# Transformer layer with forget-gate attention, S5 mixing, paged decode and squared-ReLU feed-forward

A Trainium2 kernel in Tile, and a series of changes to it. Each change is traced through the code, then its result is given.

The kernel normalises 1,056 token rows, projects them with matrices split into high and low float32r parts, and runs forget-gate attention, an S5 state-space mixer, paged sample attention, a sigmoid gate and a squared-ReLU feed-forward stage. TensorE accumulates in PSUM banks, ScalarE and VectorE evacuate and split, GpSimd forms sums, and the sync queue issues most DMAs. The feed-forward stage uses a seven-product block scheme: 16 trips in pool `up` write squared activations to `gd`, then `psD` products accumulate into four `pacc` tiles. Pools open and close in turn, so later pools take the bytes of closed ones. Semaphores generated from tile accesses order all engines, and a tile gets its slot at its first write.

## The inputs

The reference program's inputs, by name, type and shape:

~~~text
x_prompt: float32 [1, 1024, 1024]
x_sample: float32 [8, 4, 1024]
cache_k: float32 [1, 40, 128, 8, 64]
cache_v: float32 [1, 40, 128, 8, 64]
cache_logf: float32 [1, 40, 128, 8]
state_re: float32 [1, 8, 32, 64]
state_im: float32 [1, 8, 32, 64]
page_table: int32 [8, 4]
p_prompt: float32 [1, 1, 1024, 256]
p_sample: float32 [1, 8, 4, 256]
ln_in_g: float32 [1024]
ln_in_b: float32 [1024]
w_in: float32 [1, 1024, 2056]
b_f: float32 [1, 8]
lam_re: float32 [1, 32, 64]
lam_im: float32 [1, 32, 64]
log_dt: float32 [1, 32]
b_re: float32 [1, 32, 64, 16]
b_im: float32 [1, 32, 64, 16]
c_re: float32 [1, 32, 16, 64]
c_im: float32 [1, 32, 16, 64]
d_skip: float32 [1, 32, 16]
w_glu: float32 [1, 512, 512]
b_glu: float32 [1, 512]
w_out: float32 [1, 1024, 1024]
ln1_g: float32 [1, 1024]
ln1_b: float32 [1, 1024]
w_up: float32 [1, 1024, 4096]
w_down: float32 [1, 4096, 1024]
w_pe: float32 [1, 256, 1024]
w_pg: float32 [1, 1024, 1024]
b_pg: float32 [1, 1024]
ln2_g: float32 [1, 1024]
ln2_b: float32 [1, 1024]
~~~

## The kernel

This version passes the check below. Parts that the changes do not touch are left out, as marked.

~~~python
from contextlib import ExitStack
import numpy as np
import concourse.bass as bass
import concourse.tile as tile
from concourse import mybir
F32 = mybir.dt.float32
F32R = mybir.dt.float32r
I32 = mybir.dt.int32
U32 = mybir.dt.uint32
AF = mybir.ActivationFunctionType
ALU = mybir.AluOpType
AX = mybir.AxisListType
PSUM = bass.MemoryType.PSUM
DRAM = bass.MemoryType.DRAM
D = 1024
T = 1024
NS = 32
NT = T + NS
KD = D // 128
CH = NT // 3
HN = NT // 2
PC = NT // 4
H = 8
HD = 64
AW = 512
L = 8
NC = T // L
CB = NC + 8
NG = 32
GH = 16
FF = 4096
ALPHA = float(2.0 ** 0.25)
EPS = 1e-5
NEG = -1e30
TWO_PI = 6.283185307179586
MAGIC = 12582912.0
# ... lines 37 to 60 left out
def fox_s5_step(tc, a, o):
    nc = tc.nc
    V, S, G, PE, SY = nc.vector, nc.scalar, nc.gpsimd, nc.tensor, nc.sync
    ctx = ExitStack()
    def pool(name, bufs=1, stack=ctx, side="left", space=None):
        if space is DRAM:
            return stack.enter_context(tc.tile_pool(name=name, bufs=bufs, space=space))
        kw = {} if space is None else {"space": space}
        return stack.enter_context(tc.tile_pool(name=name, bufs=bufs, side=side, reuse_waits="tile", **kw))
    def tt(e, out, x, y, op):
        e.tensor_tensor(out, x, y, op=op)
    def ts(e, out, x, s1, op0, s2=None, op1=None):
        if op1 is None:
            e.tensor_scalar(out, x, s1, None, op0=op0)
        else:
            e.tensor_scalar(out, x, s1, s2, op0=op0, op1=op1)
    def stt(out, x, s, y, op0, op1):
        V.scalar_tensor_tensor(out=out, in0=x, scalar=s, in1=y, op0=op0, op1=op1)
    def f(x):
        return x.bitcast(F32)
    MUL, ADD, SUB, MAX, MIN = ALU.mult, ALU.add, ALU.subtract, ALU.max, ALU.min
# ... lines 82 to 85 left out
    def psum(name, **bufs):
        if cur:
            cur["ctx"].close()
        cur["ctx"] = ExitStack()
        cur["pool"] = pool(name, stack=cur["ctx"], space=PSUM)
        cur["bufs"] = bufs
    def bank2(name, tag="w"):
        return cur["pool"].tile([128, 2, 512], F32, tag=tag, name=name, bufs=cur["bufs"][tag])
    def bank(name="x", tag="b"):
        return cur["pool"].tile([128, 512], F32, tag=tag, name=name, bufs=cur["bufs"][tag])
    psum("psA", w=2, b=2, f=2)
    cst = cp.tile([128, OM], F32, name="cst")
    ident = cst[:, IDENT:IDENT + 128]
    hd = dp.tile([NT, D], F32, name="hd")
    qd = dp.tile([2, AW, NT], F32, name="qd")
    kkd = dp.tile([2, AW, NT], F32, name="kkd")
    vd = dp.tile([NT, AW], F32, name="vd")
    mixd = dp.tile([D, NT], F32, name="mixd")
    ud = dp.tile([4, 128, L * CB], F32, name="ud")
    yd = dp.tile([4, 128, L * CB], F32, name="yd")
    kd = dp.tile([NG, GH, 128], F32, name="kd")
    rld = dp.tile([H, T], F32, name="rld")
    mxd = dp.tile([H, 2, 8, 128], F32, name="mxd")
    cad = dp.tile([H, 10, T], F32, name="cad")
    pfd = dp.tile([8, H, 512], F32, name="pfd")
    lfd = dp.tile([8, H, 4], F32, name="lfd")
    w_in = a["w_in"][0]
    tiles = [(i * 128, 128) for i in range(8)] + [(T, NS)]
    mh = cp.tile([128, 1], F32, name="mh")
    V.memset(mh, -0.5)
    def tok_rows(prompt, sample, t0, r):
        return prompt[t0:t0 + r] if t0 < T else sample
    x_p, x_s = a["x_prompt"][0], a["x_sample"].rearrange("b t d -> (b t) d")
    def col128(vec, n, name, p=cp):
        t = p.tile([128, n], F32, name=name)
        SY.dma_start(out=t, in_=vec.rearrange("(k p) -> p k", p=128))
        return t
    def bcast(vec, name, p):
        t = p.tile([128, D], F32, name=name)
        SY.dma_start(out=t, in_=vec.rearrange("(o d) -> o d", o=1).broadcast_to([128, D]))
        return t
    def load_w(ap, nk=8, hi_eng=None):
        raw = wp.tile([128, nk, 128], F32, tag="raw", name="raw", bufs=2)
        SY.dma_start(out=raw, in_=ap.rearrange("(k p) c -> p k c", p=128))
        hi = wp.tile([128, nk, 128], F32R, tag="whi", name="whi", bufs=2)
        lo = wp.tile([128, nk, 128], F32R, tag="wlo", name="wlo", bufs=2)
        S.copy(hi, raw)
        tt(V, lo, raw, f(hi), SUB)
        return hi, lo
    def mm3(outs, w, x, nk):
        whi, wlo = w
        xhi, xlo = x
        for out, c0, n in outs:
            for k in range(nk):
                for i, (wt, xt) in enumerate(((whi, xhi), (whi, xlo), (wlo, xhi))):
                    PE.matmul(out, lhsT=wt[:, k], rhs=xt[:, k, c0:c0 + n],
                              start=(k == 0 and i == 0), stop=(k == nk - 1 and i == 2))
    def dense(w, x, nk, n=CH, last=CH):
        p2, p1 = bank2("mm2"), bank("mm1")
        mm3([(p2[:, 0, :n], 0, n), (p2[:, 1, :n], n, n), (p1[:, :last], 2 * n, last)], w, x, nk)
        return p2[:, :, :n], p1[:, :last]
    def ln_norm(p, halves, r):
        st = p.tile([128, 2, 6], F32, tag="lnst", name="st", bufs=3)
        for j, x in enumerate(halves):
            V.bn_stats(out=st[:r, j, :], in_=x)
        mv = p.tile([128, 2], F32, tag="lnmv", name="mv", bufs=3)
        V.bn_aggr(out=mv[:r], in_=st[:r])
        rs = p.tile([128, 1], F32, tag="lnrs", name="rs", bufs=3)
        ts(V, rs[:r], mv[:r, 1:2], EPS, ADD)
        tt(G, rs[:r], rs[:r], mh[:r], ALU.pow)
        nb = p.tile([128, 1], F32, tag="lnnb", name="nb", bufs=3)
        stt(nb[:r], mv[:r, 0:1], -1.0, rs[:r], MUL, MUL)
        return nb, rs
    hctx = ExitStack()
    hp = pool("hT", stack=hctx)
    hhi = hp.tile([128, KD, NT], F32R, name="hhi")
    hlo = hp.tile([128, KD, NT], F32R, name="hlo")
    with ExitStack() as st0:
        lp = pool("ln0", stack=st0, side="right")
        def load_x(i):
            t0, r = tiles[i]
            xt = lp.tile([128, D], F32, tag="x", name="xt", bufs=3)
            SY.dma_start(out=xt[:r], in_=tok_rows(x_p, x_s, t0, r))
            return xt
# ... lines 170 to 173 left out
        wvh = lp.tile([128, KD, AW], F32R, name="wvh")
        wvl = lp.tile([128, KD, AW], F32R, name="wvl")
        for k in range(0, KD, 2):
            raw = wp.tile([128, 2, AW], F32, tag="raw", name="rawv", bufs=2)
# ... lines 178 to 182 left out
        for i, (t0, r) in enumerate(tiles):
            xt = xts[i] if i < 3 else load_x(i)
            nb, rs = ln_norm(lp, [xt[:r, :512], xt[:r, 512:]], r)
            ht = lp.tile([128, D], F32, tag="h", name="ht", bufs=2)
# ... lines 187 to 200 left out
            vs = lp.tile([128, AW], F32, tag="v", name="vs", bufs=2)
# ... lines 202 to 213 left out
    with ExitStack() as st1:
# ... lines 215 to 217 left out
        def bc(x, shape, *axes):
            for ax in axes:
                x = x.unsqueeze(ax)
            return x.broadcast_to(shape)
        def small(name):
            return sc.tile([128, NG], F32, name=name)
        def flip(name="xps"):
            return bank(name, "f")
        lamt = sc.tile([64, 2, 64], F32, name="lamt")
# ... lines 227 to 231 left out
        lam = sc.tile([128, 2, NG], F32, name="lam")
# ... lines 233 to 236 left out
        def exp_acc(x, name):
            n, r, q = small(name + "n"), small(name + "r"), small(name + "q")
            ni = sc.tile([128, NG], I32, name=name + "i")
# ... lines 240 to 258 left out
        def wrap(x, name):
            n, r = small(name + "n"), small(name + "r")
            ts(V, n, x, 1.0 / TWO_PI, MUL, MAGIC, ADD)
            ts(V, n, n, MAGIC, SUB)
            stt(r, n, -C1, x, MUL, ADD)
            stt(r, n, -C2, r, MUL, ADD)
            stt(r, n, -C3, r, MUL, ADD)
            ts(V, r, r, 3.1415925, MIN, -3.1415925, MAX)
            return r
        hpi = sc.tile([128, 1], F32, name="hpi")
# ... lines 269 to 279 left out
        pr = sc.tile([128, 9, NG], F32, name="pr")
        pi = sc.tile([128, 9, NG], F32, name="pi")
# ... lines 282 to 285 left out
        ta = sc.tile([128, 4, NG], F32, name="ta")
# ... lines 287 to 311 left out
        bbr, bbi = (sc.tile(sh, F32, name=n) for n in ("bbr", "bbi"))
        bri = ep.tile([128, 2, NG, GH], F32, tag="e", name="bri")
        bre, bim = bri[:, 0], bri[:, 1]
        tc1 = ep.tile(sh, F32, tag="kt", name="tc1", bufs=1)
# ... lines 316 to 324 left out
        p1, p2 = (sc.tile([128, 9, NG], F32, name=n) for n in ("p1", "p2"))
        q1, q2 = (sc.tile([128, L, NG], F32, name=n) for n in ("q1", "q2"))
# ... lines 327 to 336 left out
        crr, cii = (sc.tile([128, NG, GH], F32, name=n) for n in ("crr", "cii"))
        for dst, nm in ((crr, "c_re"), (cii, "c_im")):
            ct = ep.tile([128, 4, 2, HD], F32, tag="e", name="ct")
# ... lines 340 to 345 left out
        h0 = sc.tile([128, 8, NG], F32, name="h0")
        h0w = sc.tile([128, 8, NG], F32, name="h0w")
        for dst, order in ((h0, ("state_re", "state_im")), (h0w, ("state_im", "state_re"))):
            t = ep.tile([128, 2, 2, HD], F32, tag="e", name="h0t")
# ... lines 350 to 355 left out
        fs = sc.tile([128, 8, NG], F32, name="fs")
        a4 = sc.tile([128, 2, NG], F32, name="a4")
# ... lines 358 to 364 left out
        hlast = sc.tile([128, NG], F32, name="hlast")
# ... lines 366 to 372 left out
        fr, fh, fl_ = (sc.tile([128, 16], F32, name=n) for n in ("fr", "fh_", "fl_"))
        fhr = sc.tile([128, 16], F32R, name="fhr")
        m8p = sc.tile([128, 16], F32, name="m8p")
# ... lines 376 to 384 left out
        def tables(m):
            tcos = sp.tile(sh, F32, tag="tcos", name="tcos")
            tsin = sp.tile(sh, F32, tag="tsin", name="tsin")
            q = slice(4 * m, 4 * m + 4)
            t1, t2 = (sp.tile(sh, F32, tag=n, name=n) for n in ("ra", "rb"))
            tt(V, t1, bc(fh[:, q], sh, 2), bc(iota, sh, 1), MUL)
            tt(V, t2, bc(fl_[:, q], sh, 2), bc(iota, sh, 1), MUL)
            n = sp.tile(sh, F32, tag="rc", name="rn")
# ... lines 393 to 402 left out
        dsk = sc.tile([128, 8], F32, name="dsk")
# ... lines 404 to 407 left out
        def operators(m):
            gs = slice(8 * m, 8 * m + 8)
            def outer(x, y, n):
                xb = x[:, gs].unsqueeze(2).broadcast_to([128, 8, n, GH])
                yb = y[:, :, gs].rearrange("p j g -> p g j").unsqueeze(3).broadcast_to([128, 8, n, GH])
                return xb, yb
            pt_ = sp.tile([128, 8, 9, GH], F32, tag="pts", name="pts", bufs=2)
            tmp = sp.tile([128, 8, 9, GH], F32, tag="cat", name="cat", bufs=1)
# ... lines 416 to 419 left out
            ab = sp.tile([128, 8, L, GH], F32, tag="ab", name="ab", bufs=1)
            abt = sp.tile([128, 8, L, GH], F32, tag="cat", name="abt", bufs=1)
# ... lines 422 to 424 left out
            q_ = sp.tile([128, 8, 128], F32, tag="qt", name="qt", bufs=2)
# ... lines 426 to 431 left out
            bs = sp.tile([128, 8, 32], F32, tag="bs", name="bs")
# ... lines 433 to 442 left out
            ks = sp.tile([128, 2, 128], F32, tag="ks", name="ks", bufs=1)
# ... lines 444 to 449 left out
            tp = sp.tile([128, 8, 128], F32, tag="toep", name="toep", bufs=2)
# ... lines 451 to 455 left out
        def chunks(w):
            for c in range(3):
                ps = bank("mmc", ptag[0])[:, :CH]
                mm3([(ps, c * CH, CH)], w, (hhi, hlo), KD)
                yield c, ps
        u_t = {}
        def project_u(m):
            w = load_w(w_in[:, 3 * AW + H + 128 * m:3 * AW + H + 128 * (m + 1)])
            us = sp.tile([128, L, CB], F32, tag="us", name="us", bufs=1)
# ... lines 465 to 473 left out
            ut = sp.tile([128, 8, CB], F32, tag="ut", name="ut", bufs=2)
# ... lines 475 to 478 left out
        def mixer(m):
            ut, q_, pt_, tp = u_t.pop(m), qt.pop(m), pts.pop(m), toep.pop(m)
            q4 = slice(4 * m, 4 * m + 4)
            xs = sp.tile([128, 4, 2, CB], F32, tag="xs", name="xs")
# ... lines 483 to 494 left out
            xa, xb, ra, rb = (sp.tile(sh, F32, tag=n, name=n) for n in ("xa", "xb", "ra", "rb"))
# ... lines 496 to 501 left out
            rm = sp.tile(sh, F32, tag="rc", name="rm")
# ... lines 503 to 509 left out
            hs = sp.tile([128, 4, 2, NC + 1], F32, tag="hs", name="hs")
            G.memset(hs[:, :, :, 0:1], 0.0)
            ha, hb = (sp.tile(sh, F32, tag=n, name=n) for n in ("ra", "rb"))
            ra, rb = (sp.tile(sh, F32, tag=n, name=n) for n in ("rc", "rd"))
# ... lines 514 to 525 left out
            yg = sp.tile([128, 8, CB], F32, tag="us", name="yg")
# ... lines 527 to 546 left out
        if True:
            rawf = sp.tile([128, KD, H], F32, tag="ra", name="rawf")
            SY.dma_start(out=rawf, in_=w_in[:, 3 * AW:3 * AW + H].rearrange("(k p) c -> p k c", p=128))
            wf = sp.tile([128, KD, 40], F32R, tag="xs", name="wf")
# ... lines 551 to 553 left out
            bf = sc.tile([8, 1], F32, name="bf")
            SY.dma_start(out=bf, in_=a["b_f"].rearrange("o h -> h o"))
            fx = ep.tile([8, 3, CH], F32, tag="e", name="fx")
# ... lines 557 to 568 left out
            A, B, C, Dd = (sp.tile([128, 72], F32, tag=t, name=n) for n, t in
# ... lines 570 to 585 left out
            lf = ep.tile([8, NT], F32, tag="e", name="lf")
# ... lines 587 to 597 left out
            one = sp.tile([8, T], F32, tag="qt", name="one", bufs=2)
            G.memset(one, 1.0)
            c_ = ep.tile([8, T], F32, tag="e", name="csum")
            V.tensor_tensor_scan(out=c_, data0=one, data1=lf[:, 0:T], initial=0.0, op0=MUL, op1=ADD)
            cx = ep.tile([128, T], F32R, tag="e", name="cx")
# ... lines 603 to 609 left out
        ks_t = cp.tile([128, 4, NS], F32, name="kst")
        qs_t = cp.tile([128, 4, NS], F32, name="qst")
        def project_k(m):
            w = load_w(w_in[:, AW + 128 * m:AW + 128 * (m + 1)])
            ke = ep.tile([128, NT], F32, tag="e", name="ke")
            for c, ps in chunks(w):
                cs_ = slice(c * CH, (c + 1) * CH)
                kh = ep.tile([128, CH], F32R, tag="eh", name="kh")
                kl = ep.tile([128, CH], F32R, tag="el", name="kl")
# ... lines 619 to 625 left out
            for u in range(3):
                kt = ep.tile([128, 4, 128], F32, tag="kt", name="kt", bufs=1)
# ... lines 628 to 638 left out
        def project_q(m):
            w = load_w(w_in[:, 128 * m:128 * (m + 1)])
            for c, ps in chunks(w):
                cs_ = slice(c * CH, (c + 1) * CH)
                qh = ep.tile([128, CH], F32R, tag="eh", name="qh")
                ql = ep.tile([128, CH], F32R, tag="el", name="ql")
                S.mul(qh, ps, -0.125)
                stt(ql, ps, -0.125, f(qh), MUL, SUB)
                SY.dma_start(out=qd[0, 128 * m:128 * m + 128, cs_], in_=f(qh))
                SY.dma_start(out=qd[1, 128 * m:128 * m + 128, cs_], in_=f(ql))
            tt(G, qs_t[:, m], f(qh[:, CH - NS:CH]), f(ql[:, CH - NS:CH]), ADD)
# ... lines 650 to 660 left out
        so = sc.tile([128, 3, 128], F32, name="so")
# ... lines 662 to 676 left out
    msk = ap_.tile([128, 512], F32, name="msk", bufs=1)
    G.memset(msk[:, 0:384], 0.0)
    G.tensor_copy(msk[:, 384:512], cst[:, TRI:TRI + 128])
    lsum = ap_.tile([128, H, 12], F32, name="lsum", bufs=1)
    def maxima(h):
        hs_ = slice(h * 64, h * 64 + 64)
        qa = aq_.tile([128, T], F32R, tag="qa", name="qa", bufs=3)
        qb = aq_.tile([128, T], F32R, tag="qb", name="qb", bufs=3)
        ka = aq_.tile([128, T], F32R, tag="ka", name="ka", bufs=3)
        kb = aq_.tile([128, T], F32R, tag="kb", name="kb", bufs=3)
# ... lines 687 to 694 left out
        nm = ap_.tile([128, 8], F32, tag="nm", name="nm")
        for i in range(8):
            W = 128 * (i + 1)
# ... lines 698 to 700 left out
            if nb == 2:
                nm1 = ap_.tile([128, 1], F32, tag="nm1", name="nm1")
            for c in range(nb):
# ... lines 704 to 710 left out
                else:
                    V.tensor_tensor_reduce(out=ps, in0=ps, in1=msk[:, 512 - n:512], scale=1.0,
                                           scalar=nm1 if c else -3.0 * NEG, op0=ADD, op1=MIN, accum_out=nm[:, i:i + 1])
            for c, ps in enumerate(ss):
                S.activation(out=ps, in_=ps, func=AF.Exp, scale=-1.0, bias=nm[:, i:i + 1],
# ... lines 716 to 719 left out
        mx = ap_.tile([8, 2, 128], F32R, tag="mx", name="mx")
# ... lines 721 to 725 left out
    def values(h):
        hs_ = slice(h * 64, h * 64 + 64)
        qa, qb, ka, kb = at.pop(h)
        vr = aq_.tile([128, 8, HD], F32, tag="vr", name="vr")
        SY.dma_start(out=vr, in_=vd[0:T].rearrange("(i p) c -> p i c", p=128)[:, :, hs_])
        vv = aq_.tile([128, 8, 2, HD], F32R, tag="vv", name="vv")
# ... lines 732 to 734 left out
        for j in range(8):
            q0 = 128 * j
            ps_ = {}
            for u, (lo, hi) in enumerate(((q0, 512), (max(q0, 512), T))):
# ... lines 739 to 746 left out
                pe = ap_.tile([128, 512], F32, tag="pe", name="pe", bufs=4)[:, 0:n]
                S.activation(out=pe, in_=ps, func=AF.Exp, scale=-1.0)
                ph = ap_.tile([128, 512], F32R, tag="ph", name="ph", bufs=4)[:, 0:n]
                V.tensor_copy(ph, pe)
                pl = ap_.tile([128, 512], F32R, tag="pl", name="pl", bufs=4)[:, 0:n]
                tt(G, pl, pe, f(ph), SUB)
                ps_[u] = (ph, pl)
            for u, (lo, hi) in enumerate(((q0, 512), (max(q0, 512), T))):
# ... lines 755 to 761 left out
                if j == last:
                    ol = ap_.tile([64, 512], F32, tag="ol", name="ol", bufs=1)
                    S.copy(ol, po[u][64:128])
                    oh = ap_.tile([64, 512], F32, tag="oh", name="oh")
# ... lines 766 to 770 left out
    def steps(n):
        for _ in range(n):
            next(ahead, None)
# ... lines 774 to 777 left out
    for h in range(H):
        for j, _ in enumerate(values(h)):
            steps(2 if j == 7 else 1)
    rl = ap_.tile([128, H, 8], F32, name="rl", bufs=1)
    tt(V, lsum[:, :, 4:8], lsum[:, :, 4:8], lsum[:, :, 8:12], ADD)
# ... lines 783 to 785 left out
    rlt = ap_.tile([64, 128], F32, name="rlt", bufs=1)
# ... lines 787 to 789 left out
    with ExitStack() as st1:
        bp = pool("smp", 2, stack=st1)
        om_c = bp.tile([128, 512], F32, name="om_c", bufs=1)
        SY.dma_start(out=om_c, in_=a["consts"][:, OM:END])
        pt32 = a["page_table"].rearrange("b p -> (b p)").bitcast(I32).rearrange("(n w) -> n w", w=2)[:, 0:1]
        idx = bp.tile([32, 1], I32, name="idx", bufs=1)
        SY.dma_start(out=idx, in_=pt32)
        idr = bp.tile([1, 32], I32, name="idr", bufs=1)
        SY.dma_start(out=idr, in_=pt32.rearrange("n w -> w n"))
        pf = bp.tile([32, 128, H], F32, name="pf", bufs=1)
# ... lines 800 to 802 left out
        pfh = bp.tile([32, H, 128], F32, name="pfh", bufs=1)
# ... lines 804 to 806 left out
        c_ = bp.tile([64, 516], F32, name="c_", bufs=1)
        SY.dma_start(out=c_[:, 0:512], in_=pfd.rearrange("b h t -> (b h) t"))
        SY.dma_start(out=c_[:, 512:516], in_=lfd.rearrange("b h t -> (b h) t"))
        on = bp.tile([64, 516], F32, name="on", bufs=1)
        G.memset(on, 1.0)
        cc = bp.tile([64, 516], F32, name="cc", bufs=1)
        V.tensor_tensor_scan(out=cc, data0=on, data1=c_, initial=0.0, op0=MUL, op1=ADD)
        nc_ = bp.tile([64, 516], F32, name="nc_", bufs=1)
        ts(V, nc_, cc, -1.0, MUL)
        qbd = bp.tile([128, 8, 4, 32], F32, name="qbd", bufs=1)
# ... lines 817 to 820 left out
        vsm = bp.tile([NS, AW], F32, name="vsm", bufs=1)
        SY.dma_start(out=vsm, in_=vd[T:NT])
        oT = bp.tile([128, 4, NS], F32, name="oT", bufs=1)
        for half in range(2):
            sel = cst[0:64, SEL + half * 128:SEL + half * 128 + 128]
            kTs = []
            for b4 in range(4):
                b = half * 4 + b4
                kT = bp.tile([128, 4, 4, 128], F32, tag="kT", name="kT", bufs=4)
                for g in range(4):
                    kp = bp.tile([128, AW], F32, tag="kp", name="kp", bufs=3)
# ... lines 832 to 837 left out
                    if g % 2:
                        V.tensor_copy(kT[:, :, g], t)
                    else:
                        S.copy(kT[:, :, g], t)
                kTs.append(kT)
            ps = bank("ssm", "f")
            PE.matmul(ps, lhsT=sel, rhs=nc_[:, 0:512], start=True, stop=False, skip_group_check=True)
            for hp_ in range(4):
                for b4 in range(4):
                    PE.matmul(ps[b4 * 32:b4 * 32 + 32], lhsT=qbd[:, half * 4 + b4, hp_],
                              rhs=kTs[b4][:, hp_].rearrange("p g c -> p (g c)"), start=False,
                              stop=(hp_ == 3 and b4 == 3), tile_position=(0, b4 * 32), skip_group_check=True)
            pn = bank("ssn", "f")[:, 0:8]
            PE.matmul(pn[:, 4:8], lhsT=sel, rhs=cc[:, 512:516], start=True, stop=False, skip_group_check=True)
            PE.matmul(pn[:, 0:4], lhsT=sel, rhs=nc_[:, 512:516], start=False, stop=False, skip_group_check=True)
            for b4 in range(4):
                rows = slice(b4 * 32, b4 * 32 + 32)
                b = half * 4 + b4
                for hp_ in range(4):
                    last = hp_ == 3 and b4 == 3
                    PE.matmul(pn[rows, 0:4], lhsT=qbd[:, b, hp_], rhs=ks_t[:, hp_, 4 * b:4 * b + 4], start=False,
                              stop=last, tile_position=(0, b4 * 32), skip_group_check=True)
            cq = bp.tile([128, 4], F32, tag="cq", name="cq")
            tt(V, cq, pn[:, 4:8], cst[:, QM:QM + 4], MUL)
            cq1 = bp.tile([128, 1], F32, tag="cq1", name="cq1")
            V.tensor_reduce(out=cq1, in_=cq, axis=AX.X, op=ADD)
            p = bp.tile([128, 516], F32, tag="p", name="p")
            ts(V, p[:, 0:512], ps, cq1, ADD)
            stt(p[:, 512:516], pn[:, 0:4], cq1, cst[:, NM:NM + 4], ADD, ADD)
            nm = bp.tile([128, 1], F32, tag="nm", name="nm")
            V.tensor_reduce(out=nm, in_=p, axis=AX.X, op=MAX, negate=True)
            ll = bp.tile([128, 1], F32, tag="ll", name="ll")
# ... lines 870 to 872 left out
            pT = bp.tile([128, 4, 128], F32, tag="pT", name="pT", bufs=1)
# ... lines 874 to 877 left out
            pe = bp.tile([128, 8, 4], F32, tag="pe", name="pe")
# ... lines 879 to 882 left out
            pnT = bp.tile([32, 128], F32, tag="pnT", name="pnT")
            S.copy(pnT, t[0:32, 0:128])
            po = bank("po", "f")
            for g in range(5):
                for b4 in range(4):
# ... lines 888 to 892 left out
                    vp = bp.tile([128, AW], F32, tag="vp", name="vp", bufs=4)
# ... lines 894 to 899 left out
            om = bp.tile([128, AW], F32, tag="om", name="om", bufs=1)
# ... lines 901 to 907 left out
    with ExitStack() as st1:
        gp = pool("glu", stack=st1)
        NB = L * CB
        yh = gp.tile([128, 4, NB], F32R, name="yh")
        yl = gp.tile([128, 4, NB], F32R, name="yl")
        for m in range(4):
            yf = gp.tile([128, NB], F32, tag="yf", name="yf", bufs=2)
# ... lines 915 to 917 left out
        for m in range(4):
            w = load_w(a["w_glu"][0][:, 128 * m:128 * m + 128], nk=4)
            sg = gp.tile([128, NB], F32, tag="sg", name="sg", bufs=2)
# ... lines 921 to 925 left out
            yf = gp.tile([128, NB], F32, tag="yf", name="yf2", bufs=2)
            SY.dma_start(out=yf, in_=yd[m])
            mo = gp.tile([128, NT], F32, tag="mo", name="mo")
# ... lines 929 to 934 left out
    ed = dp.tile([D, NT], F32, name="ed")
    with ExitStack() as st2:
        pp = pool("ple", stack=st2, side="right")
        peh = pp.tile([128, 2, NT], F32R, name="peh")
        pel = pp.tile([128, 2, NT], F32R, name="pel")
        for i, (t0, r) in enumerate(tiles):
            pt_ = pp.tile([128, 256], F32, tag="p", name="pt", bufs=3)
# ... lines 942 to 948 left out
        for m in range(8):
            w = load_w(a["w_pe"][0][:, 128 * m:128 * m + 128], nk=2)
            em = pp.tile([128, NT], F32, tag="em", name="em", bufs=2)
            for c in range(3):
                ps = bank("mmpe", "s")[:, :CH]
                mm3([(ps, c * CH, CH)], w, (peh, pel), 2)
                S.copy(em[:, c * CH:(c + 1) * CH], ps)
            SY.dma_start(out=ed[128 * m:128 * m + 128], in_=em)
    mixv = mixd.rearrange("(k p) t -> p k t", p=128)
    dv = "p (c n) -> p c n"
# ... lines 959 to 964 left out
    for kh, th in ((1, 0), (1, 1), (0, 0), (0, 1)):
        p = h1b if (kh, th) == (0, 1) else h1p
        ub[kh, th] = [p.tile([128, 4, HN], F32R, name=f"u{n}{kh}{th}") for n in "hl"]
    with ExitStack() as st1:
        wop = pool("wo", stack=st1, side="right")
        op = pool("out", 2, stack=st1)
        woh = wop.tile([128, KD, D], F32R, name="woh")
        wol = wop.tile([128, KD, D], F32R, name="wol")
        for k in range(KD):
            raw = op.tile([128, D], F32, tag="rawo", name="rawo")
# ... lines 975 to 978 left out
        def finish():
            z, t0, r = pend.pop(0)
            u_ = op.tile([128, KD, 128], F32, tag="u", name="u", bufs=1)
            for c in range(2):
# ... lines 983 to 985 left out
                for k in range(4):
                    j = 4 * c + k
                    S.activation(out=u_[:, j, :r], in_=pt_[:, k, :r], func=AF.Identity,
                                 scale=g1[:, j:j + 1], bias=b1[:, j:j + 1])
            for kh in range(2):
                for th, lo, hi in ((0, t0, min(t0 + r, HN)), (1, max(t0, HN), t0 + r)):
                    if lo < hi:
                        x = u_[:, 4 * kh:4 * kh + 4, lo - t0:hi - t0]
                        uh, ul = (z[:, :, lo - HN * th:hi - HN * th] for z in ub[kh, th])
                        V.tensor_copy(uh, x)
                        tt(V, ul, x, f(uh), SUB)
        for i, (t0, r) in enumerate(tiles):
            ht = op.tile([128, D], F32, tag="ht", name="ht")
            SY.dma_start(out=ht[:r], in_=hd[t0:t0 + r])
            pss = [bank("pso") for c in range(2)]
            for k0 in (0, 4):
                mx = op.tile([128, 4, 128], F32, tag="mx", name="mx")
                SY.dma_start(out=mx[:, :, :r], in_=mixv[:, k0:k0 + 4, t0:t0 + r])
                if k0 == 0 and t0 < T:
                    rb = op.tile([128, 4, 128], F32, tag="rb", name="rb")
# ... lines 1006 to 1009 left out
                mh_ = op.tile([128, 4, 128], F32R, tag="mxh", name="mxh")
                ml_ = op.tile([128, 4, 128], F32R, tag="mxl", name="mxl")
                S.copy(mh_[:, :, :r], mx[:, :, :r])
                tt(V, ml_[:, :, :r], mx[:, :, :r], f(mh_[:, :, :r]), SUB)
                for c, ps in enumerate(pss):
                    cs_ = slice(c * 512, (c + 1) * 512)
                    for k in range(4):
                        for j, (x, w) in enumerate(((mh_, woh), (mh_, wol), (ml_, woh))):
                            PE.matmul(ps[:r], lhsT=x[:, k, :r], rhs=w[:, k0 + k, cs_],
                                      start=(k0 + k + j == 0), stop=(k0 + k == KD - 1 and j == 2))
            z = op.tile([128, D], F32, tag="z", name="z", bufs=3)
            for c, ps in enumerate(pss):
# ... lines 1022 to 1030 left out
    accd = [dp.tile([128, NT], F32, name=f"accd{i}") for i in range(KD)]
    gd = [dp.tile([256, NT], F32, name=f"gd{i}") for i in range(FF // 256)]
# ... lines 1033 to 1035 left out
    tb = {j: [tp_.tile([128, 4, HN], F32R, name=f"t{n}{j}") for n in "hl"] for j in (3, 1, 0, 2)}
    def split(x, hi, lo, e=V):
        S.copy(hi, x)
        tt(e, lo, x, f(hi), SUB)
    with ExitStack() as st1:
        pp = pool("gate", stack=st1)
        for m in range(8):
            w = load_w(a["w_pg"][0][:, 128 * m:128 * m + 128])
            if m < 4:
                x, y = [pp.tile([128, 2, HN], F32, tag=f"x{j}", name="x") for j in range(2)]
            sg = pp.tile([128, NT], F32, tag="sg", name="sgp", bufs=2)
            for th in range(2):
                ps = bank2("mmg")
                for c in range(2):
                    for k in range(KD):
                        xh, xl = (x[:, k % 4, c * PC:(c + 1) * PC] for x in ub[k // 4, th])
                        for n, (wt, xt) in enumerate(((w[0], xh), (w[0], xl), (w[1], xh))):
                            PE.matmul(ps[:, c, :PC], lhsT=wt[:, k], rhs=xt, start=(k == 0 and n == 0),
                                      stop=(k == KD - 1 and n == 2))
                S.activation(out=sg[:, th * HN:(th + 1) * HN].rearrange(dv, c=2), in_=ps[:, :, :PC], func=AF.Sigmoid,
                             bias=bpg[:, m:m + 1])
            em = pp.tile([128, NT], F32, tag="em", name="emr", bufs=2)
            SY.dma_start(out=em, in_=ed[128 * m:128 * m + 128])
            tt(V, em, em, sg, MUL)
            h1 = pp.tile([128, 2, HN], F32, tag="h1", name="h1t", bufs=2)
            for th in range(2):
                uh, ul = ub[m // 4, th]
                tt(G, h1[:, th], f(uh[:, m % 4]), f(ul[:, m % 4]), ADD)
            stt(em, h1.rearrange("p a n -> p (a n)"), ALPHA, em, MUL, ADD)
            G.dma_start(out=accd[m], in_=em)
            if m < 4:
                k = m
                for th in range(2):
                    for kh, z in enumerate((x, y)):
                        uh, ul = ub[kh, th]
                        tt(G, z[:, th], f(uh[:, k]), f(ul[:, k]), ADD)
                x11, x12, x21, x22 = x[:, 0], x[:, 1], y[:, 0], y[:, 1]
                tt(G, x11, x12, x11, SUB)
# ... lines 1074 to 1076 left out
                for t, (hi, lo) in zip((x11, x22, x12, x21), (tb[j] for j in range(4))):
                    split(t, hi[:, k], lo[:, k])
    h1bctx.close()
    def sums(p, x11, x12, x21, x22, n):
        s1, s2, s3, s4 = (p.tile([128, 4 if p is up_ else n, 128], F32, tag=f"s{j}", name="s")[:, 0:n] for j in range(4))
        tt(G, s1, x21, x22, ADD)
        tt(G, s2, s1, x11, SUB)
        tt(G, s3, x11, x21, SUB)
        tt(G, s4, x12, s2, SUB)
        return s1, s2, s3, s4
    def ring(p, x, n, bufs, e=V):
        x_ = p.tile([128, 2, 4 if p is up_ else n, 128], F32R, tag="a", name="a", bufs=bufs)[:, :, 0:n]
        split(x, x_[:, 0], x_[:, 1], e)
        return x_[:, 0], x_[:, 1]
    def wraw():
        return (wp.tile([128, 8, 128], d, tag=t, name=t, bufs=2)
                for t, d in (("raw", F32), ("whi", F32R), ("wlo", F32R)))
    def product(ps, w, x, n, start):
        for k in range(n):
            for j, (wt, xt) in enumerate(((w[0], x[0]), (w[0], x[1]), (w[1], x[0]))):
                for p in range(2):
                    PE.matmul(ps[p][:, :PC], lhsT=wt[:, k], rhs=xt[:, k, p * PC:(p + 1) * PC],
                              start=(start and k == 0 and j == 0), stop=(k == n - 1 and j == 2), skip_group_check=True)
    psum("psU", a=2, c=2, b=4)
    xs_ = (ub[0, 0], tb[1], ub[1, 0], tb[0], tb[2], ub[1, 1], tb[3])
    NP_ = FF // 256
    NG_ = NP_ // 2
# ... lines 1104 to 1106 left out
    def gslot(shape):
        n = gn[0] % 3
        gn[0] += 1
        return dn.tile(shape, F32, tag=f"g{n}", name="g")
    def put(x, e=V):
        xx = dn.tile([128, 2, 2, HN], F32R, tag="x", name="x", bufs=8)
        split(x, xx[:, 0], xx[:, 1], e)
        return xx[:, 0], xx[:, 1]
    def gload(gr):
        res = []
        for z in (gr, gr + NG_):
            g = gslot([128, 2, NT])
            SY.dma_start(out=g, in_=gd[z].rearrange("(k p) t -> p k t", p=128))
            res += [g[:, :, 0:HN], g[:, :, HN:NT]]
        return res
    def gprep(xs_, x11, x12, x21, x22):
        xs_[P1] = put(x11)
        yield
        tt(G, x11, x12, x11, SUB)
        xs_[P2] = put(x21)
        yield
        xs_[P3] = put(x22)
        yield
        xs_[P5] = put(x11)
        tt(G, x12, x22, x12, SUB)
        yield
        xs_[P7] = put(x12, V)
        tt(G, x22, x22, x11, SUB)
        yield
        xs_[P6] = put(x22)
        tt(G, x21, x21, x22, SUB)
        yield
        xs_[P4] = put(x21, V)
        yield
    def q(x, fh, dh):
        return x.rearrange("p (f k h) c -> p f k h c", f=2, k=2)[:, fh, :, dh]
    def dload(gr, m):
        raw, hi, lo = wraw()
        for j, z in enumerate((2 * gr, 2 * gr + NP_)):
            for dh in range(2):
                d0 = (4 * dh + m) * 128
                SY.dma_start(out=q(raw, j, dh),
                             in_=a["w_down"][0][z * 128:z * 128 + 256, d0:d0 + 128].rearrange("(k p) c -> p k c", p=128))
        return raw, hi, lo
    def accload(m):
        for u in range(2):
            SY.dma_start(out=pacc[m][:, P2 + 2 * u:P4 + 2 * u], in_=accd[m + 4 * u].rearrange("p (a n) -> p a n", a=2))
    def dsums(p, w, bufs):
        raw, hi, lo = w
        ss = sums(p, q(raw, 0, 0), q(raw, 1, 0), q(raw, 0, 1), q(raw, 1, 1), 2)
        s1, s2, s3, s4 = (ring(p, x, 2, bufs, G) for x in ss)
        x11, x12, x22 = ((q(hi, fh, dh), q(lo, fh, dh)) for fh, dh in ((0, 0), (1, 0), (1, 1)))
        return (P1, x11), (P2, x12), (P3, s4), (P5, s1), (P7, s3), (P6, s2), (P4, x22)
    with ExitStack() as st1:
        up_ = pool("up", stack=st1)
        for i in range(NP_):
            r0, hi, lo = wraw()
            tl = lambda n: [up_.tile([128, PC], F32, tag=f"{n}{p}", name=n) for p in range(2)]
            p1, p5, u2, v = (tl(n) for n in ("p1", "p5", "u2", "v"))
            r1 = up_.tile([128, KD, 128], F32, tag="raw", name="raw1", bufs=2)
            for z, raw in ((i, r0), (i + NP_, r1)):
                SY.dma_start(out=raw, in_=a["w_up"][0][:, z * 128:z * 128 + 128].rearrange("(k p) c -> p k c", p=128))
            split(r0, hi, lo)
            s1, s2, s3, s4 = sums(up_, r0[:, 0:4], r0[:, 4:8], r1[:, 0:4], r1[:, 4:8], 4)
            ca, cb = (up_.tile([128, NT], F32, tag=n, name=n) for n in ("ca", "cb"))
            s2, s1, s3, s4, x22 = (ring(up_, x, 4, 7) for x in (s2, s1, s3, s4, r1[:, 4:8]))
            ws = [(hi[:, 0:4], lo[:, 0:4]), s2, (hi[:, 4:8], lo[:, 4:8]), s1, s3, s4, x22]
            last = i == NP_ - 1
            pa, pb, pc = ([bank(n, n[1]) for p in range(2)] for n in ("pa", "pb", "pc"))
            at = lambda x, h, p: x[:, h * HN + p * PC:h * HN + (p + 1) * PC]
            def evac(n):
                for p in range(2):
# ... lines 1179 to 1182 left out
                    elif n == 2:
                        S.copy(at(ca, 0, p), pa[p][:, :PC])
                    elif n == 3:
                        S.copy(p5[p], pc[p][:, :PC])
                    elif n == 4:
                        tt(V, v[p], pb[p][:, :PC], p1[p], ADD)
                        tt(G, at(cb, 1, p), v[p], p5[p], ADD)
                    elif n == 5:
                        tt(V, at(ca, 1, p), pc[p][:, :PC], u2[p], ADD)
                    else:
                        tt(V, at(cb, 0, p), (pd if last else pb)[p][:, :PC], (v if last else p1)[p], ADD)
            def square(h):
                z, c = ((i, ca), (i + NP_, cb))[h]
                stt(c, c, 0.0, c, MAX, MUL)
                return (SY if last else G).dma_start(out=gd[z // 2][z % 2 * 128:z % 2 * 128 + 128], in_=c)
            if not last:
                for n in (0, 2, 1, 3, 4, 5, 6) if i == 0 else (0, 1, 3, 2, 4, 5, 6):
                    product((pa, pb, pa, pc, pb, pc, pb)[n], ws[n], xs_[n], 4, n in (0, 1, 3))
                    evac(n)
                square(0)
# ... lines 1203 to 1205 left out
            for n in (1, 3, 0, 5, 2, 4, 6):
                product((pa, pb, pa, pc, pb, pc, pd)[n], ws[n], xs_[n], 4, n in (0, 1, 3, 6))
                if n in (3, 0):
                    evac(n)
# ... lines 1210 to 1214 left out
            pacc[0] = dn.tile([128, 8, HN], F32, name="pacc0")
            xs_ = {}
            st = gprep(xs_, *gload(0))
            w, w1 = dload(0, 0), dload(0, 1)
            with tc.manual_schedule(engines={mybir.EngineType.Activation, mybir.EngineType.DVE}):
                next(st)
# ... lines 1221 to 1224 left out
                next(st)
                split(*w)
                evac(4)
                evac(6)
                tc.keep_in_program_order(square(0))
                accload(0)
                ws = dsums(up_, w, 7)
                next(st)
                next(st)
                tc.keep_in_program_order(square(1))
                next(st)
    psum("psD", b=8)
    dctx = ExitStack()
    dw = pool("downw", stack=dctx)
    pap = pool("pacc", stack=dctx)
    pacc.update({m: pap.tile([128, 8, HN], F32, name=f"pacc{m}") for m in (2, 3, 1)})
    acc = [pacc[m % 4][:, P2 + m // 4 * 2:P4 + m // 4 * 2].rearrange("p a n -> p (a n)") for m in range(KD)]
    for gr in range(NG_ - 1):
        if gr:
            xs_ = {}
            for _ in gprep(xs_, *gload(gr)):
                pass
        for m in range(4):
            if gr or m:
                w = dload(gr, m) if gr or m > 1 else w1
                if gr == 0:
                    accload(m)
                split(*w)
                ws = dsums(dw, w, 8)
            for j, w in ws:
                ps = [bank("pd") for p in range(2)]
                product(ps, w, xs_[j], 2, True)
                for p in range(2):
                    o = pacc[m][:, j, p * PC:(p + 1) * PC]
                    if gr == 0 and j < P2:
                        S.copy(o, ps[p][:, :PC])
                    else:
                        tt(V, o, ps[p][:, :PC], o, ADD)
            if gr == NG_ - 2:
                x = pacc[m]
                for n, (o, z) in enumerate(((P6, P1), (P2, P1), (P3, P5), (P7, P6), (P3, P6), (P4, P7), (P8, P5), (P8, P7))):
                    tt((V, G, G, V, V, V, G, G)[n], x[:, o], x[:, o], x[:, z], ADD)
    x11, x12, x21, x22 = gload(NG_ - 1)
    xs_ = [(put(x11), put(x21)), (put(x12), put(x22))]
    ws = []
    for m in range(4):
        raw, hi, lo = dload(NG_ - 1, m)
        if m < 2:
            split(raw, hi, lo)
            ws.append([[(q(hi, fh, dh), q(lo, fh, dh)) for fh in range(2)] for dh in range(2)])
        else:
            ws.append([[ring(dw, q(raw, fh, dh), 2, 8) for fh in range(2)] for dh in range(2)])
    psum("psL", w=2, b=4)
    with ExitStack() as st1:
# ... lines 1279 to 1284 left out
        for c0 in range(0, NT, PC):
            th = c0 // HN
            for m in range(KD):
                ps = bank("mml")[:, :PC]
                for fh in range(2):
                    w, x = ws[m % 4][m // 4][fh], xs_[th][fh]
                    for k in range(2):
                        for j, (wt, xt) in enumerate(((w[0], x[0]), (w[0], x[1]), (w[1], x[0]))):
                            PE.matmul(ps, lhsT=wt[:, k], rhs=xt[:, k, c0 - th * HN:c0 - th * HN + PC],
                                      start=(fh + k + j == 0), stop=(fh + k == 2 and j == 2))
                o = acc[m][:, c0:c0 + PC]
                tt(V, o, ps, o, ADD)
# ... lines 1297 to 1314 left out
_INS = ["x_prompt", "x_sample", "cache_k", "cache_v", "cache_logf", "state_re", "state_im", "page_table",
# ... lines 1316 to 1318 left out
_OUTS = [("o_yp", (T, D), (1, T, D)), ("o_ys", (NS, D), (8, 4, D)),
# ... lines 1320 to 1323 left out
def kernel(**inputs):
# ... lines 1325 to 1328 left out
    for name in _INS + ["consts"]:
        x = shape_constants() if name == "consts" else np.ascontiguousarray(inputs[name])
        if x.dtype.kind in "iu":
            x = x.astype(np.int64)
        arrays[f"in_{name}_dram"] = x
        a[name] = nc.dram_tensor(f"in_{name}_dram", x.shape, mybir.dt.from_np(x.dtype), kind="ExternalInput").ap()
    for name, shape, _ in _OUTS:
        a[name] = nc.dram_tensor(f"out_{name}_dram", shape, F32, kind="ExternalOutput").ap()
# ... lines 1337 to 1341 left out
~~~

## The check

Each version is built for the chip and then run in the instruction-level simulator with its race detector on. The run must end, and the outputs must be finite and agree with the reference within bounds. A version can fail by a data race (a PSUM bank conflict among them), a semaphore race, a deadlock, NaN or inf, wrong values, a read of memory that it has not written, or a refusal by the build. The simulator fills memory that was never written with NaN and refuses most reads of bytes that still belong to an earlier tile. Tile gives a tile its slot at its first write; tiles of one tag take their slots in the order in which the code first writes them, while other ready work may be reordered; a deadlock over slots is found when the kernel is built.

## Change 1, to the kernel above

~~~diff
--- before.py
+++ after.py
@@ -962,7 +962,7 @@
     h1bctx = ExitStack()
     h1b = pool("h1b", stack=h1bctx)
     ub = {}
-    for kh, th in ((1, 0), (1, 1), (0, 0), (0, 1)):
+    for kh, th in ((0, 0), (1, 0), (1, 1), (0, 1)):
         p = h1b if (kh, th) == (0, 1) else h1p
         ub[kh, th] = [p.tile([128, 4, HN], F32R, name=f"u{n}{kh}{th}") for n in "hl"]
     with ExitStack() as st1:
~~~

The change creates the `ub[0, 0]` pair first among the three pairs placed in `h1p`, ahead of `ub[1, 0]` and `ub[1, 1]`. Two things are to be checked: whether the bytes each `ub` pair now takes in `h1p` are released by their earlier tiles without waiting on `finish`, and whether every reader, `xs_` included, still finds its half by key with only `ub[0, 1]` in `h1b`.

Each `ub` tile is `[128, 4, HN]` of 4-byte elements, 4 x 528 x 4 = 8,448 bytes per partition. A pair takes 16,896 bytes and the three pairs in `h1p` take 50,688 in either order, so the new list only permutes equal blocks. Whatever tiles held these bytes before belong to pools closed before `ub = {}`. Every reader of those tiles stands earlier in the code, and none reads `ub`, `z` or `u_`. The first writes, `V.tensor_copy(uh, x)` and `tt(V, ul, x, f(uh), SUB)`, wait for those bytes only on work that runs without `finish`.

The names `f"u{n}{kh}{th}"` give each tile its own tag, and `p = h1b if (kh, th) == (0, 1) else h1p` still sends only key `(0, 1)` to `h1b`. The gate reads `ub[k // 4, th]`, `ub[m // 4, th]` and `ub[kh, th]` before `h1bctx.close()`. After it, `xs_` takes `ub[0, 0]`, `ub[1, 0]` and `ub[1, 1]`, all in `h1p`. Every half is found by its key and is still live.

Verdict: it passes the check.

Result: the version passed the check.

## Change 2, to the kernel above

~~~diff
--- before.py
+++ after.py
@@ -1078,7 +1078,7 @@
                     split(t, hi[:, k], lo[:, k])
     h1bctx.close()
     def sums(p, x11, x12, x21, x22, n):
-        s1, s2, s3, s4 = (p.tile([128, 4 if p is up_ else n, 128], F32, tag=f"s{j}", name="s")[:, 0:n] for j in range(4))
+        s1, s2, s3, s4 = (p.tile([128, n, 128], F32, tag=f"s{j}", name="s") for j in range(4))
         tt(G, s1, x21, x22, ADD)
         tt(G, s2, s1, x11, SUB)
         tt(G, s3, x11, x21, SUB)
~~~

The change makes `sums` request its `s0` to `s3` tiles at exactly `n` blocks in every pool, instead of four blocks sliced to `n` in `up_`. Two things are to be checked: whether `up_` slots shared by four-block and two-block tiles are sized for the larger, and whether each two-block tile's first write in `dsums` waits for all readers of the four-block tile before it.

In `up_` the tags `s0` to `s3` now carry two shapes: `[128, 4, 128]`, 2,048 bytes per partition, and `[128, 2, 128]` from `dsums(up_, w, 7)`, 1,024 bytes. Tiles of one tag share slots sized for the largest of them, so each slot stays at 2,048 bytes. At `n` = 4 the old slice was the whole tile. At `n` = 2 it was the first two blocks, with the same 128-element step. Every access touches the same bytes of its slot, and in `downw` the size was already `n`.

The pool `up` has one buffer per tag by default. The last four-block tiles are read by `tt(G, s2, s1, x11, SUB)`, `tt(G, s4, x12, s2, SUB)` and both instructions of `split` inside `ring`. A slot is released after all accessors of its tile, and the two-block `tt(G, s1, x21, x22, ADD)` takes it only then. Those splits fill `"a"` tiles whose slots come back from `product` calls of the 16-trip loop. None of these reads a two-block tile, so the wait ends.

Verdict: it passes the check.

Result: the version passed the check.

## Change 3, to the kernel above

~~~diff
--- before.py
+++ after.py
@@ -1062,7 +1062,7 @@
                 uh, ul = ub[m // 4, th]
                 tt(G, h1[:, th], f(uh[:, m % 4]), f(ul[:, m % 4]), ADD)
             stt(em, h1.rearrange("p a n -> p (a n)"), ALPHA, em, MUL, ADD)
-            G.dma_start(out=accd[m], in_=em)
+            SY.dma_start(out=accd[m], in_=em)
             if m < 4:
                 k = m
                 for th in range(2):
~~~

The change issues the store of `em` into `accd[m]` from the sync queue instead of the GpSimd queue. Two things are to be checked: whether the reads of `accd` in `accload` wait for the full completion of the matching store, and whether a store waiting in the sync queue for `stt` never stands ahead of a load that this `stt` needs.

`accd[m]` is a tile of `dp` with one store per `m`, eight in all, and `accload(m)` reads `accd[m]` and `accd[m + 4]`. Both sides now leave the sync queue, which alone does not order a read after a write: the Trainium skill's page "DMA: Bandwidth & Descriptors" states that only the full increment of 16 shows that the data has landed. The read-after-write on the tracked tile puts a wait on that completion before each load, whichever queue issued the store. The transfer is a plain F32 copy of 128 rows of 4,224 bytes, which needs neither cast nor accumulate.

The `stt` of trip `m` needs `em` loaded from `ed`, `sg` from the matmuls on `load_w`, and `h1` from GpSimd adds. Its sync loads precede it in the same trip, and the store depends on `stt`, so the store is queued behind them. A load standing behind the store belongs to a later trip or a later stage. With two `em` buffers, trip `m + 2` waits for the store of trip `m`. These edges run only from later work to earlier work, so no circle forms.

Verdict: it passes the check.

Result: the version passed the check.

## Change 4, to the kernel above

~~~diff
--- before.py
+++ after.py
@@ -1233,6 +1233,8 @@
                 next(st)
                 tc.keep_in_program_order(square(1))
                 next(st)
+            split(*w1)
+            ws = ws, dsums(up_, w1, 7)
     psum("psD", b=8)
     dctx = ExitStack()
     dw = pool("downw", stack=dctx)
@@ -1245,13 +1247,12 @@
             for _ in gprep(xs_, *gload(gr)):
                 pass
         for m in range(4):
-            if gr or m:
-                w = dload(gr, m) if gr or m > 1 else w1
-                if gr == 0:
-                    accload(m)
+            if gr or m > 1:
+                w = dload(gr, m)
                 split(*w)
-                ws = dsums(dw, w, 8)
-            for j, w in ws:
+            if gr == 0 and m:
+                accload(m)
+            for j, w in dsums(dw, w, 8) if gr or m > 1 else ws[m]:
                 ps = [bank("pd") for p in range(2)]
                 product(ps, w, xs_[j], 2, True)
                 for p in range(2):
~~~

The change splits `w1` and builds its `dsums` operands in `up_` before `psD` opens, so the `m == 1` products of group 0 read `ws[1]`. Two things are to be checked: whether `pacc` and `downw` tiles needed before `ws[1]` is consumed lie clear of bytes its tiles hold, and whether both `dsums` calls' eight `ring` tiles get seven `"a"` slots without a circular wait.

The four `ring` tiles of `ws[1]` lie in `up_`, which takes 8,448 + 8,192 + 8,192 + 8,448 + 28,672 = 61,952 bytes per partition. `downw` (20,480) and `pacc` (50,688) open where `up_` closed and cover all of it, so their tiles wait for `up_` tiles to be released. `pacc[0]` is in `dn`, but `pacc[1]` is in `pap`.

At `m == 1` the products for `P1`, `P2`, `P3` and `P5` each take two `"pd"` tiles, and these fill all eight banks of `psD`. A bank returns only after its copy or add into `pacc[1]`. `pacc[1]` waits for the `ws[1]` tiles on its bytes, among them `s3` or `s2`, which the `P7` and `P6` products read. `P7` needs a ninth bank, so the circle is closed.

The two `dsums` calls ask for eight of seven `"a"` slots. The eighth waits for `ws[0]`, whose products are evacuated into `pacc[0]` without needing `ws[1]`. That place gives its slot back, and the build stops at the banks.

Verdict: it deadlocks.

Result: the version deadlocked.

~~~text
DeadlockException: Deadlock detected!
Tile g_13700 (needed by I-13701, InstDMACopy from kernel.py::1119) is waiting for a slot of tag 'g2' of pool 'down' (bufs=1); all of that tag's slots are held by g_13105.
Tile g_14291 (needed by I-14292, InstDMACopy from kernel.py::1119) is waiting for a slot of tag 'g0' of pool 'down' (bufs=1); all of that tag's slots are held by g_13107.
Tile g_14293 (needed by I-14294, InstDMACopy from kernel.py::1119) is waiting for a slot of tag 'g1' of pool 'down' (bufs=1); all of that tag's slots are held by g_13698.
Tile x_13113 (needed by I-13114, InstTensorCopy from kernel.py::1038) is waiting for a slot of tag 'x' (without tag= or offset=, a tile's tag is its name) of pool 'down' (bufs=8); all of that tag's slots are held by x_12493, x_12499, x_12504, x_12507, x_12543, x_12547, x_12553, x_13109.
[cut]
~~~
